# A change to a kernel

A Trainium2 kernel in raw Bass. Each change is traced through the code before it is run; then its result is given, and at the end why.

## The inputs

From the reference program:

~~~python
D_MODEL = 1024
BATCH = 1
SEQ = 512
DEPTH = 1
N_HEADS = 8
HEAD_DIM = 64
ATTN_WIDTH = N_HEADS * HEAD_DIM
IDX_HEADS = 4
IDX_DIM = 64
TOPK_MAX = 256
Q_BLOCK = 128
POOL_WINDOWS = (2, 4, 8, 16)
POOL_GROUPS = 4
POOL_GROUP_DIM = 128
POOL_WIDTH = POOL_GROUPS * POOL_GROUP_DIM
D_FF = 2816
CONV_WIDTH = 3
EPS = 1e-6
N_MOD = 6
IN_SIZES = (ATTN_WIDTH, ATTN_WIDTH, ATTN_WIDTH,
            IDX_HEADS * IDX_DIM, IDX_DIM, IDX_HEADS,
            POOL_WIDTH,
            D_MODEL, D_MODEL)
IN_TOTAL = sum(IN_SIZES)
kernel_name = "hybrid_dsa_pool_convffn_block"
_drawn_inputs = setup_inputs
def setup_inputs(seed: int = 0) -> dict:
    key = jax.random.key(seed)
    ks = jax.random.split(key, 20)
    f = jnp.float32
    D = D_MODEL
    nrm = lambda k, shape, fan: jax.random.normal(k, shape, f) * (fan ** -0.5)
    return {
        "x": jax.random.normal(ks[0], (BATCH, SEQ, D), f),
        "c": jax.random.normal(ks[1], (BATCH, D), f),
        "w_ada": nrm(ks[2], (DEPTH, D, N_MOD * D), D) * 0.5,
        "b_ada": jax.random.normal(ks[3], (DEPTH, N_MOD * D), f) * 0.02,
        "norm1_g": 1.0 + 0.05 * jax.random.normal(ks[4], (DEPTH, D), f),
        "w_in": nrm(ks[5], (DEPTH, D, IN_TOTAL), D),
        "q_norm_g": 1.0 + 0.05 * jax.random.normal(ks[6], (DEPTH, HEAD_DIM), f),
        "k_norm_g": 1.0 + 0.05 * jax.random.normal(ks[7], (DEPTH, HEAD_DIM), f),
        "w_attn_br": nrm(ks[8], (DEPTH, ATTN_WIDTH, D), ATTN_WIDTH),
        "w_pool_grp": nrm(ks[9], (DEPTH, POOL_GROUPS, POOL_GROUP_DIM, POOL_GROUP_DIM), POOL_GROUP_DIM),
        "pool_scale": 1.0 + 0.1 * jax.random.normal(ks[10], (DEPTH, POOL_WIDTH), f),
        "w_pool_br": nrm(ks[11], (DEPTH, POOL_WIDTH, D), POOL_WIDTH),
        "w_out": nrm(ks[12], (DEPTH, D, D), D),
        "norm2_g": 1.0 + 0.05 * jax.random.normal(ks[13], (DEPTH, D), f),
        "w_up": nrm(ks[14], (DEPTH, D, 2 * D_FF), D),
        "conv_w": nrm(ks[15], (DEPTH, CONV_WIDTH, 2 * D_FF), CONV_WIDTH),
        "conv_b": jax.random.normal(ks[16], (DEPTH, 2 * D_FF), f) * 0.02,
        "w_down": nrm(ks[17], (DEPTH, D_FF, D), D_FF),
    }
def setup_inputs(seed=0):
    import zlib
    import numpy as np
    out = dict(_drawn_inputs(seed))
    spreads = {}
    factors = {'norm1_g': 3.005,
     'q_norm_g': 8.0,
     'k_norm_g': 8.0,
     'pool_scale': 3.569,
     'norm2_g': 3.736,
     'conv_b': 8.0}
    for name, (base, spread) in spreads.items():
        noise = np.random.default_rng([zlib.crc32(name.encode()), seed]).standard_normal(out[name].shape)
        drawn = base * np.exp(spread * noise) if base else spread * noise
        out[name] = __import__('jax').numpy.asarray(drawn.astype(out[name].dtype))
    for name, factor in factors.items():
        out[name] = (out[name] * factor).astype(out[name].dtype)
    return out
~~~

## The kernel

This version passes the check below. Parts that the changes do not touch are left out, as marked.

~~~python
from contextlib import ExitStack
import concourse.bass as bass
from concourse import mybir
F32 = mybir.dt.float32
F32R = mybir.dt.float32r
ALU = mybir.AluOpType
ACT = mybir.ActivationFunctionType
AX_X = mybir.AxisListType.X
P = 128
S, D, FF = 512, 1024, 2816
H, HD = 8, 64
IH = 4
TOPK = 128
TAPS = 3
EPS = 1e-6
NT = S // P
KD = D // P
KA = H * HD // P
KF = FF // P
NPAIR = H // 2
# ... lines 21 to 23 left out
C_Q, C_K, C_V, C_QI, C_KI = 0, 512, 1024, 1536, 1792
C_U = C_KI + HD + IH
C_GA, C_GP = C_U + 512, C_U + 512 + D
# ... lines 27 to 31 left out
NSTAGE = 3
NRING = 3
NBANK = 3
def slope(h):
    return 2.0 ** (-8.0 * (h + 1) / H)
def offset(i):
    return i * (i + 1) // 2 * P
NPAIRS = offset(NT)
# ... lines 40 to 46 stand in the diff
    return range(IH * (n - 1), IH * n) if n else ()
# ... lines 48 to 57 stand in the diff
        self.units = []
        self.unit = {}
        self.chunk = {}
        self.bank = []
        self.before = []
        self.drains = []
        self.last_use = []
        self.item_of = []
        self.mods = KD
    def mod(self, j, q):
# ... lines 68 to 70 left out
    def load(self, w, columns, k0, k1, names):
        self.items.append(("w", w, columns, k0, k1))
        for part, name in enumerate(names):
            self.units.append((k1 - k0, part))
            self.item_of.append(len(self.items) - 1)
            if name is not None:
                self.unit[name] = len(self.units) - 1
        self.last_use.append(("unit", len(self.units)))
# ... lines 79 to 85 stand in the diff
            self.chunk[name] = n
            self.drains.append(drain)
    def group(self, g):
        self.units.append((1, g))
        self.item_of.append(None)
        self.unit["mg", g] = len(self.units) - 1
        self.opens((("mg", g), "dve"))
    def pair(self, w, kind, m, c0, nk, drain):
        self.load(w, (c0 + m * P,), 0, nk, [(kind, m), (kind, m + 1)])
        self.opens(((kind, m), drain), ((kind, m + 1), drain))
def schedule():
    s = Schedule()
# ... lines 98 to 138 stand in the diff
    for m in range(KF):
        s.load("up", (m * P, FF + m * P), 0, KD, [("ua", m), ("ub", m)])
# ... lines 141 to 148 left out
def build_layer(nc, x, c, w_ada, b_ada, norm1_g, w_in, q_norm_g, k_norm_g, w_attn_br, w_pool_grp, pool_scale,
                w_pool_br, w_out, norm2_g, w_up, conv_w, conv_b, w_down, out):
    sch = schedule()
    drained_count = []
    so_far = {"act": 0, "dve": 0}
    for who in sch.drains:
# ... lines 155 to 166 left out
    with ExitStack() as ctx:
# ... lines 168 to 179 left out
        ident = place("ident", [P, P], F32)
# ... lines 181 to 186 left out
        mod = place("mod", [P, 6 * KD], F32)
        gs = place("gs", [P, 2, KD], F32)
        invn = place("invn", [P, PAD], F32)
        stat = place("stat", [P, 3, NT * 2 * H], F32)
        tstat = place("tstat", [P, 4, NT], F32)
        alibi = place("alibi", [P, NT * H], F32)
# ... lines 193 to 199 left out
        hT = place("hT", [P, 2, KD, S], F32R)
# ... lines 201 to 203 left out
        def arena(name, shape, dt, kb):
            return place(name, shape, dt, base + int(kb * K1))
# ... lines 206 to 210 left out
        ada_first = [[place(f"ada{q}_{j}", [P, 2, D], F32,
                            hT_at + n * 8 * K1 if n < 4 else base + (36, 44, 52, 64)[n - 4] * K1)
                      for j, n in enumerate((2 * q, 2 * q + 1))] for q in range(KD // 2)]
        qT = arena("qT", [P, 2, KA, S], F32R, 0)
# ... lines 215 to 233 stand in the diff
        pmean = [arena(f"pmean{n}", [P, S], F32, 72.25 + 2 * n) for n in range(2)]
        pooled = [arena(f"pooled{n}", [P, 2, S], F32R, (103, 80)[n]) for n in range(2)]
        mix = arena("mix", [P, 2, KA, S], F32R, 48)
        ypool = arena("ypool", [P, KD, S], F32, 64)
        pT = arena("pT", [P, 2, 2, S], F32R, 80)
        logit = arena("logit", [P, 2, S], F32, 93)
        prob = arena("prob", [P, 2, S], F32, 97)
        macc = arena("macc", [P, D], F32, 103)
# ... lines 242 to 252 stand in the diff
        ost = arena("ost", [P, 2, NT, P], F32, 96)
        banks = [ctx.enter_context(nc.psum_tensor(f"bank{n}", [P, S], F32)) for n in range(8)]
        SC, PT, OB = banks[3:5], banks[5:7], banks[7]
        HEADS = (OB, banks[2])
        def sem(name):
            return ctx.enter_context(nc.semaphore(name))
# ... lines 259 to 261 left out
        ada_last_in = [sem(f"ada_last_in{q}") for q in range(KD // 2)]
# ... lines 263 to 267 left out
        high = sem("high")
        low = sem("low")
        used = sem("used")
        drained = {"act": sem("drained_act"), "dve": sem("drained_dve")}
# ... lines 272 to 286 left out
        mod_first = sem("mod_first")
        mod_row = sem("mod_row")
        mod_turn = sem("mod_turn")
        mod_col = sem("mod_col")
        mod_ok = sem("mod_ok")
# ... lines 292 to 295 left out
        sq_used = sem("sq_used")
        qk_mean = sem("qk_mean")
        qk_root = sem("qk_root")
        qk_inv = sem("qk_inv")
        kroot_ok = sem("kroot_ok")
        kroot_t = sem("kroot_t")
# ... lines 302 to 318 left out
        p_ok = sem("p_ok")
# ... lines 320 to 332 left out
        pair_lo = sem("pair_lo")
        m_ok = sem("m_ok")
        m_hi = sem("m_hi")
        m_lo = sem("m_lo")
# ... lines 337 to 348 left out
            def did(self, ins, signal=None):
                signal = self.step if signal is None else signal
                self.n[id(signal)] = self.n.get(id(signal), 0) + 1
                ins.then_inc(signal, 1)
                self.last = (signal, self.n[id(signal)])
                return self.last
# ... lines 355 to 357 left out
        def bank(name):
            return banks[sch.bank[sch.chunk[name]]]
# ... lines 360 to 364 left out
        def await_bank(eng, name):
            before = sch.before[sch.chunk[name]]
            if before is not None:
                who, n = drained_count[before]
                eng.wait_ge(drained[who], n)
        landed = []
        slot_total = [0] * NSTAGE
        for n, item in enumerate(sch.items):
# ... lines 373 to 391 left out
        def _(sp):
# ... lines 393 to 416 left out
            def load_last(q):
                sp.dma_start(ada_last[q][:, :, :], ada[:, 2 * q:2 * q + 2, 5 * D:6 * D]
                             ).then_inc(ada_last_in[q], 16)
# ... lines 420 to 427 left out
            for r, src in ((V_Q, q_norm_g), (V_K, k_norm_g)):
                for half in range(2):
                    sp.dma_start(rows[r:r + 1, 0, half * HD:(half + 1) * HD], src).then_inc(rows_in, 16)
            load_first(1, 0)
            taps = conv_w[0].rearrange("j (m p) -> (j m) p", p=P)
            sp.dma_start(rows[:, 1, :], taps[0:P, :]).then_inc(rows_in, 16)
            sp.dma_start(rows[0:TAPS * 2 * KF - P, 2, :], taps[P:TAPS * 2 * KF, :]).then_inc(rows_in, 16)
            sp.dma_start(rows[TAPS * 2 * KF - P:(TAPS + 1) * 2 * KF - P, 2, :],
                         conv_b[0].rearrange("(m p) -> m p", p=P)).then_inc(rows_in, 16)
            sp.dma_start(wgrp[:, :, :], w_pool_grp[0].rearrange("g c d -> c g d")).then_inc(wgrp_in, 16)
            for q in range(1, KD // 2):
                for j in range(2):
# ... lines 440 to 453 stand in the diff
                sp.dma_start(out_v[:, :, m * P:(m + 1) * P], ost[:, m % 2, :, :]).then_inc(stored[m % 2], 16)
            for n in range(2):
                sp.wait_ge(stored[n], 16 * (KD // 2))
        @block.gpsimd
        def _(pool):
            pool.memset(ident[:, :], 0.0).then_inc(consts, 1)
            pool.memset(cap[:, :], -TAKEN_BELOW).then_inc(consts, 1)
# ... lines 461 to 488 left out
            def window_sums(g):
# ... lines 490 to 496 left out
                while have < WINDOWS[g]:
# ... lines 498 to 508 left out
                    src, have = dst, 2 * have
            def pooled_low(g):
                pool.wait_ge(p_hi, g + 1)
                pool.tensor_tensor(pooled[g % 2][:, 1, :], pmean[g % 2][:, :], pooled[g % 2][:, 0, :].bitcast(F32),
                                   ALU.subtract).then_inc(p_lo, 1)
            def k_low(m):
                pool.wait_ge(k_hi, m + 1)
                pool.tensor_tensor(kT[:, 1, m, :], knorm[:, m % 2, :], kT[:, 0, m, :].bitcast(F32),
                                   ALU.subtract).then_inc(k_lo, 1)
            def through(name):
                low_parts(sch.unit[name] + 1)
            def mod_rows(j, q):
# ... lines 521 to 527 stand in the diff
                    row = stage[:, item % NSTAGE, r * D:(r + 1) * D]
                    c_k = csil[:, k:k + 1].to_broadcast([P, D])
                    pool.wait_ge(mod_sum, KD * (j - 1) + k)
                    if k == 0:
                        pool.tensor_tensor(macc[:, :], row, c_k, ALU.mult).then_inc(mod_sum, 1)
                    else:
                        pool.tensor_tensor(row, row, c_k, ALU.mult).then_inc(mod_term, 1)
                        pool.wait_ge(mod_term, k)
# ... lines 536 to 563 stand in the diff
            me = Progress(act, act_step)
            made = [0]
            def high_parts(upto):
                while made[0] < min(upto, len(sch.units)):
# ... lines 568 to 570 left out
                    else:
                        await_item(act, sch.item_of[n])
# ... lines 573 to 577 left out
            def chunk(name):
                await_chunk(act, name)
                high_parts(sch.unit[name] + 1 + NRING)
# ... lines 581 to 626 left out
            def squared(n, name):
                if n >= 2:
                    act.wait_ge(sq_used, n - 1)
                me.did(act.activation(sq[:, n % 2, :], bank(name)[:, :], ACT.Square), sq_ok)
# ... lines 631 to 638 left out
            def v_high(m):
                act.wait_ge(v_t, m + 1)
                me.did(act.activation(vS[:, :, 0, 2 * m:2 * m + 2, :],
                                      PT[m % 2][:, :].rearrange("p (t h d) -> p t h d", t=NT, h=2), ACT.Copy), v_hi)
            def v_raw(m):
                chunk(("v", m))
                if m >= 2:
                    act.wait_ge(v_t, m - 1)
                me.did(act.activation(vraw[:, m % 2, :], bank(("v", m))[:, :], ACT.Copy), drained["act"])
            def mixed(g):
                name = ("mg", g)
                chunk(name)
                me.did(act.activation(mix[:, 0, g, :], bank(name)[:, :], ACT.Copy,
                                      scale=vec[:, V_POOL + g:V_POOL + g + 1]), part_hi)
            def k_spread(m):
# ... lines 654 to 663 stand in the diff
                me.did(act.activation(kT[:, 0, m, :], knorm[:, m % 2, :], ACT.Copy), k_hi)
            def u_raw(g):
                chunk(("u", g))
                if g >= 2:
                    act.wait_ge(p_ok, g - 1)
                me.did(act.activation(u[g % 2][:, PAD:PAD + S], bank(("u", g))[:, :], ACT.Copy), drained["act"])
            def pooled_high(g):
                act.wait_ge(p_ok, g + 1)
# ... lines 672 to 709 stand in the diff
                n = (i + 1) * P
# ... lines 711 to 714 left out
                me.did(act.activation(logit[:, t % 2, 0:n], dsel[:, offset(i):offset(i + 1)], ACT.Copy,
                                      scale=alibi[:, i * H + h:i * H + h + 1]), linear)
# ... lines 717 to 725 stand in the diff
                    act.wait_ge(pv_ok, 2 * NT * (m + 1))
                    me.did(act.activation(qT[:, 0, m, :], HEADS[m % 2][:, :], ACT.Copy), pair_hi)
# ... lines 728 to 739 left out
                if 2 <= t < STEPS + 2:
                    n = (step_of(t - 2)[1] + 1) * P
                    act.wait_ge(prob_t, t - 1)
                    if t == 2:
                        act.wait_ge(k_lo, KA)
                    if t >= 4:
# ... lines 746 to 771 stand in the diff
                if m >= 2:
# ... lines 773 to 775 left out
                    me.did(act.activation(tstat[:, 2, 0:1], ones[:, 0:1], ACT.Sqrt))
# ... lines 777 to 785 stand in the diff
                me.did(act.activation(y[:, m % 2, :], bank((kind, m))[:, :], ACT.Identity,
                                      bias=conv[:, TAPS * 2 * KF + col:TAPS * 2 * KF + col + 1],
                                      scale=conv[:, (TAPS - 1) * 2 * KF + col:(TAPS - 1) * 2 * KF + col + 1]), y_tap)
# ... lines 789 to 811 left out
        def _(dve):
# ... lines 813 to 824 left out
            def mod_row_of(j, k):
                q, r = divmod(k, 2)
                if j == 1:
# ... lines 828 to 833 stand in the diff
                        await_item(dve, item)
                    row = stage[:, item % NSTAGE, r * D:(r + 1) * D]
# ... lines 836 to 839 left out
                else:
                    dve.wait_ge(mod_sum, KD * (j - 1) + k)
                    me.did(dve.scalar_tensor_tensor(out=macc[:, :], in0=row, scalar=csil[:, k:k + 1],
                                                    in1=macc[:, :], op0=ALU.mult, op1=ALU.add), mod_sum)
            def mod_rows(j, q):
# ... lines 845 to 853 stand in the diff
                me.did(dve.tensor_tensor(mod[:, j * KD:(j + 1) * KD], src,
                                         vec[:, V_ADA + j * KD:V_ADA + (j + 1) * KD], ALU.add), mod_ok)
# ... lines 856 to 947 left out
            def v_low(m):
                dve.wait_ge(v_hi, m + 1)
                low_of(vS[:, :, 1, 2 * m:2 * m + 2, :], PT[m % 2][:, :].rearrange("p (t h d) -> p t h d", t=NT, h=2),
                       vS[:, :, 0, 2 * m:2 * m + 2, :], v_lo)
            def mixed(g):
                dve.wait_ge(part_hi, 4 + KA + g + 1)
                me.did(dve.scalar_tensor_tensor(out=mix[:, 1, g, :], in0=bank(("mg", g))[:, :],
                                                scalar=vec[:, V_POOL + g:V_POOL + g + 1], in1=mix[:, 0, g, :].bitcast(F32),
                                                op0=ALU.mult, op1=ALU.subtract), drained["dve"])
# ... lines 957 to 970 left out
            def k_normed(m):
                dve.wait_ge(kroot_t, m + 1)
# ... lines 973 to 980 left out
            top_rounds(2)
# ... lines 982 to 998 stand in the diff
                me.did(dve.tensor_scalar(dsel[:, offset(i):offset(i + 1)], row_of(work, i), TAKEN_BELOW, BIG,
                                         ALU.is_gt, ALU.mult))
            me.settle()
# ... lines 1002 to 1017 stand in the diff
                    n = (i + 1) * P
# ... lines 1019 to 1033 left out
                if 2 <= t < STEPS + 2:
                    n = (step_of(t - 2)[1] + 1) * P
                    dve.wait_ge(pt_hi, t - 1)
                    low_of(pT[:, t % 2, 1, 0:n], PT[t % 2][:, 0:n], pT[:, t % 2, 0, 0:n], pt_lo)
                if t >= 11 and t % (2 * NT) == 3:
# ... lines 1039 to 1046 stand in the diff
                    await_chunk(dve, name)
                    dve.wait_ge(drained["act"], drained_count[sch.chunk["gp", m]][1])
                    me.did(dve.scalar_tensor_tensor(out=ypool[:, m, :], in0=ypool[:, m, :], scalar=1.0,
                                                    in1=bank(name)[:, :], op0=ALU.add, op1=ALU.mult),
                           drained["dve"])
# ... lines 1052 to 1057 left out
            for m in range(KD):
                if m % 2 == 0:
                    mod_rows(3, m // 2)
                await_chunk(dve, ("ab", m))
# ... lines 1062 to 1068 stand in the diff
                if m:
                    merged_low(m - 1)
            merged_low(KD - 1)
            mod_vector(3)
            for m in range(KD):
                if m % 2 == 0:
                    mod_rows(4, m // 2)
                await_chunk(dve, ("wo", m))
                me.did(dve.scalar_tensor_tensor(out=xT[:, m, :], in0=bank(("wo", m))[:, :],
                                                scalar=mod[:, 2 * KD + m:2 * KD + m + 1], in1=xT[:, m, :],
                                                op0=ALU.mult, op1=ALU.add), drained["dve"])
# ... lines 1080 to 1086 left out
            def first_taps(kind, m, y):
                col = m if kind == "ua" else KF + m
                dve.wait_ge(y_tap, 2 * m + (1 if kind == "ua" else 2))
                for back in (1, 2):
# ... lines 1091 to 1093 left out
                    me.did(dve.scalar_tensor_tensor(out=y[:, m % 2, back:], in0=bank((kind, m))[:, 0:S - back],
                                                    scalar=w, in1=y[:, m % 2, back:], op0=ALU.mult, op1=ALU.add),
                           drained["dve"] if back == 2 else None)
# ... lines 1097 to 1099 left out
            for m in range(KF):
                first_taps("ua", m, ya)
                if m:
                    gu_low(m - 1)
                first_taps("ub", m, yb)
# ... lines 1105 to 1111 stand in the diff
                await_chunk(dve, ("dn", m))
                me.did(dve.scalar_tensor_tensor(out=xT[:, m, :], in0=bank(("dn", m))[:, :],
                                                scalar=mod[:, 5 * KD + m:5 * KD + m + 1], in1=xT[:, m, :],
                                                op0=ALU.mult, op1=ALU.add), drained["dve"])
        @block.tensor
        def _(pe):
            def high_products(n, out_bank, rhs, k0=0, first=True, ks=None):
                hi = unit_split(n, 0)
                pe.wait_ge(high, n + 1)
                for k in ks or range(sch.units[n][0]):
                    for part in range(2):
                        pe.matmul(out_bank[:, :], hi[:, k, :], rhs[:, part, k0 + k, :],
                                  start=first and k == 0 and part == 0, stop=False)
            def low_products(n, out_bank, rhs, k0=0, last=True, ks=None):
                nk = sch.units[n][0]
                lo = unit_split(n, 1)
                pe.wait_ge(low, n + 1)
                for k in ks or range(nk):
                    mm = pe.matmul(out_bank[:, :], lo[:, k, :], rhs[:, 0, k0 + k, :], start=False,
                                   stop=last and k == nk - 1)
                    if k == nk - 1:
                        mm.then_inc(used, 1)
            def product(name, rhs):
                await_bank(pe, name)
                high_products(sch.unit[name], bank(name), rhs)
                low_products(sch.unit[name], bank(name), rhs)
# ... lines 1138 to 1165 left out
            def spread_roots(which):
                pe.wait_ge(diag_ok, NT * (which + 1))
                for t in range(NT):
                    mm = pe.matmul(SC[0][:, t * P:(t + 1) * P], ones[:, :], diag[:, t, :], start=True, stop=True)
                mm.then_inc(root_b, 1)
            def row_products(q, rows_q, out_banks):
                for k in (2 * q, 2 * q + 1):
                    for half in range(2):
                        mm = pe.matmul(out_banks[half][0:1, :], csil[:, k:k + 1],
                                       rows_q[:, k % 2, half * S:(half + 1) * S], start=k == 0, stop=k == KD - 1)
                if q == KD // 2 - 1:
                    mm.then_inc(mod_first, 1)
            def row_turn(row, out_bank, n):
                pe.wait_ge(mod_row, 2 * n)
                for k in range(KD):
                    mm = pe.matmul(out_bank[:, k:k + 1], row[:, k * P:(k + 1) * P], ones[0:1, 0:1],
                                   start=True, stop=True)
                mm.then_inc(mod_turn, 1)
# ... lines 1184 to 1227 left out
            def squares(n):
                pe.wait_ge(sq_ok, n + 1)
                if n == 0:
                    pe.wait_ge(wi_ok, 1)
                for t in range(NT):
                    mm = pe.matmul(OB[:, t * 2 * H + 2 * n:t * 2 * H + 2 * n + 2], sq[:, n % 2, t * P:(t + 1) * P],
                                   halves[:, :], start=True, stop=True)
                mm.then_inc(sq_used, 1)
# ... lines 1236 to 1248 left out
            def v_turn(m):
                pe.wait_ge(drained["act"], drained_count[sch.chunk["v", m]][1])
                if m >= 2:
                    pe.wait_ge(v_lo, m - 1)
                for t in range(NT):
                    mm = pe.transpose(PT[m % 2][:, t * P:(t + 1) * P], vraw[:, m % 2, t * P:(t + 1) * P], ident[:, :])
                mm.then_inc(v_t, 1)
            def k_turn(m):
                pe.wait_ge(kroot_ok, m + 1)
# ... lines 1258 to 1264 stand in the diff
                product(("mg", g), pooled[g % 2][:, :, :].rearrange("p a (k n) -> p a k n", k=1))
            product(("u", 0), hT)
# ... lines 1267 to 1291 stand in the diff
                    h, i = step_of(t)
                    r = slice((h % 2) * HD, (h % 2 + 1) * HD)
                    if t % (2 * NT) == 0:
                        pe.wait_ge(k_lo, h // 2 + 1)
                    if t < 2:
                        pe.wait_ge(kn_ok, KA)
                    else:
                        pe.wait_ge(logit_ok, t - 1)
                    for a, b in THREE:
                        mm = pe.matmul(SC[t % 2][:, 0:(i + 1) * P], qT[r, a, h // 2, i * P:(i + 1) * P],
                                       kT[r, b, h // 2, 0:(i + 1) * P], start=(a, b) == (0, 0), stop=a == 1)
                    mm.then_inc(score, 1)
                if 2 <= t < STEPS + 2:
# ... lines 1305 to 1308 left out
                    for j in range(i + 1):
                        mm = pe.transpose(PT[t % 2][:, j * P:(j + 1) * P], prob[:, t % 2, j * P:(j + 1) * P],
                                          ident[:, :])
                    mm.then_inc(prob_t, 1)
                if filler(t):
                    name, part = filler(t)
                    if part == "high":
                        await_bank(pe, name)
                    (high_products if part == "high" else low_products)(
                        sch.unit[name], bank(name), mix if name[0] == "pb" else hT)
                if 3 <= t < STEPS + 3:
                    h, i = step_of(t - 3)
                    pe.wait_ge(pt_lo, t - 2)
# ... lines 1322 to 1328 stand in the diff
                    for j in range(i + 1):
                        for a, b in THREE:
                            v = vS[:, j, a, 2 * pair:2 * pair + 2, :].rearrange("p h d -> p (h d)")
                            mm = pe.matmul(HEADS[pair % 2][0:m, i * P:(i + 1) * P], v[:, 0:m],
# ... lines 1333 to 1378 stand in the diff
                    pe.wait_ge(out_ok, m - 1)
                for t in range(NT):
                    mm = pe.transpose(PT[m % 2][:, t * P:(t + 1) * P], xT[:, m, t * P:(t + 1) * P], ident[:, :])
                mm.then_inc(out_t, 1)
# ... lines 1383 to 1400 left out
def kernel(**inputs):
# ... lines 1402 to 1407 left out
    for name in _INS:
        a = _np.ascontiguousarray(inputs[name])
        arrays[f"in_{name}_dram"] = a
        args.append(nc.dram_tensor(f"in_{name}_dram", a.shape, _mybir.dt.from_np(a.dtype), kind="ExternalInput").ap())
    for i, (shape, dtype) in enumerate(_OUTS):
        dt = _mybir.dt.from_np(_np.dtype(dtype))
        args.append(nc.dram_tensor(f"out_{i}_dram", shape, dt, kind="ExternalOutput").ap())
# ... lines 1415 to 1418 left out
~~~

## The check

Each version is built for the chip and then run in the instruction-level simulator with its race detector on. The run must end, and the outputs must be finite and agree with the reference within bounds. A version can fail by a data race, a semaphore race, a deadlock, NaN or inf, wrong values, a read of memory that it has not written, or a refusal by the build. The simulator fills memory that was never written with NaN and refuses most reads of bytes that still belong to an earlier tile. The race detector takes semaphore waits and drains, with what follows from them, as order. Queue order serves between TensorE's matmuls and transposes, except in the row-tile case below; on another engine it does not order a compute instruction's write after an earlier compute instruction's read, whatever the distance. It also counts as data races, when nothing orders them, two engines on one PSUM bank and 32-partition quadrant, reads included; two matmuls from different row tiles of one tiling mode into one bank and quadrant; and two Pool instructions in which different Q7 cores both read or both write the same 16 partitions, the cores being counted from each operand's start partition. A wait on an engine's compute instruction covers its earlier compute instructions. Most reads of SBUF or PSUM bytes last written under another tensor's name are refused, padding included.

## Change 1, to the kernel above

~~~diff
--- before.py
+++ after.py
@@ -40,7 +40,8 @@
 STEPS = NT * H
 SLOTS = STEPS + 4
 ORDER = (0, 3, 1, 2)
-FILLERS = (("gp", 0), ("gp", 1), ("pb", 0), ("gp", 2), ("pb", 1), ("gp", 3), ("pb", 2), ("pb", 3))
+FILLERS = tuple((kind, m + n) for kind, m in (("gp", 2), ("pb", 0), ("gp", 4), ("pb", 2), ("gp", 6), ("pb", 4),
+                                              ("pb", 6), ("ga", 0), ("ga", 2)) for n in range(2))
 MC, WC = 480, NT * 2 * H
 ROW_LOADS = 11
 def index_steps(n):
@@ -48,10 +49,7 @@
 def step_of(t):
     return t // NT ^ 1, ORDER[t % NT]
 def filler(t):
-    if t >= STEPS:
-        return ("ga", (t - STEPS) // 2), "low" if t % 2 else "high"
-    kind, p = FILLERS[t // 4]
-    return (kind, 2 * p + t // 2 % 2), "low" if t % 2 else "high"
+    return FILLERS[t // 2], "low" if t % 2 else "high"
 class Schedule:
     def __init__(self):
         self.items = []
@@ -79,7 +77,7 @@
     def opens(self, *named):
         for name, drain in named:
             n = len(self.chunk)
-            banks = NBANK - 1 if name[0] in ("gp", "pb") or name in (("mg", NT - 1), ("ga", 0), ("ga", 1)) else NBANK
+            banks = NBANK - 1 if name in FILLERS else NBANK
             b = (self.bank[-1] + 1) % banks if n else 0
             self.before.append(max((k for k in range(n) if self.bank[k] == b), default=None))
             self.bank.append(b)
@@ -98,41 +96,38 @@
     s.pair("in", "qi", 0, C_QI, KD, "dve")
     s.load("in", (C_KI,), 0, KD, [("kw", 0)])
     s.opens((("kw", 0), "dve"))
-    for kind, c0 in (("q", C_Q), ("u", C_U), ("k", C_K)):
+    for kind, c0 in (("q", C_Q), ("u", C_U), ("v", C_V)):
         for m in range(0, KA, 2):
             s.pair("in", kind, m, c0, KD, "dve" if kind == "q" else "act")
-    for m in range(KA):
-        if m % 2 == 0:
-            s.items.append(("w", "in", (C_V + m * P,), 0, KD))
-            s.last_use.append(None)
-            staged = len(s.items) - 1
-        s.units.append((KD, m % 2))
-        s.item_of.append(staged)
-        s.unit["v", m] = len(s.units) - 1
-        s.opens((("v", m), "act"))
-        if m % 2:
-            s.last_use[staged] = ("unit", len(s.units))
-        if m:
-            s.group(m - 1)
-    for n, (kind, p) in enumerate(FILLERS):
-        if kind == "gp":
-            s.items.append(("w", "in", (C_GP + 2 * p * P,), 0, KD))
-            for half in range(2):
-                s.units.append((KD, half))
-                s.item_of.append(len(s.items) - 1)
-                s.unit["gp", 2 * p + half] = len(s.units) - 1
-                s.opens((("gp", 2 * p + half), "act"))
-                if n == 0 and half == 0:
-                    s.group(NT - 1)
-            s.last_use.append(("unit", len(s.units)))
+    for kind, c0, n in (("k", C_K, KA), ("gp", C_GP, 2)):
+        for m in range(n):
+            if m % 2 == 0:
+                s.items.append(("w", "in", (c0 + m * P,), 0, KD))
+                s.last_use.append(None)
+            s.units.append((KD, m % 2))
+            s.item_of.append(len(s.items) - 1)
+            s.unit[kind, m] = len(s.units) - 1
+            s.opens(((kind, m), "act"))
+            if m % 2:
+                s.last_use[-1] = ("unit", len(s.units))
+            if (kind, m) != ("gp", 1):
+                if kind == "gp":
+                    s.group(KA - 1)
+                elif m < KA - 1:
+                    s.group(m)
+    columns = {"gp": C_GP, "ga": C_GA, "pb": 0, "ab": 0}
+    for n, (kind, m) in enumerate(FILLERS[::2]):
+        if kind == "pb":
+            s.pair("pb", "pb", m, 0, KA, "dve")
         else:
-            s.pair("pb", "pb", 2 * p, 0, KA, "dve")
+            s.pair("in", kind, m, columns[kind], KD, "act")
         if n % 2:
             s.mod(2, n // 2)
     for p in range(KD // 2):
-        s.pair("in", "ga", 2 * p, C_GA, KD, "act")
+        s.pair("ab", "ab", 2 * p, 0, KA, "dve")
         s.mod(3, p)
-        s.pair("ab", "ab", 2 * p, 0, KA, "dve")
+        if 2 * p + 4 < KD:
+            s.pair("in", "ga", 2 * p + 4, C_GA, KD, "act")
     for p in range(KD // 2):
         s.pair("out", "wo", 2 * p, 0, KD, "dve")
         s.mod(4, p)
@@ -215,19 +210,19 @@
         kT = arena("kT", [P, 2, KA, S], F32R, 16)
         vS = arena("vS", [P, NT, 2, H, HD], F32R, 32)
         kraw = arena("kraw", [P, KA, S], F32, 24)
-        sq = arena("sq", [P, 2, S], F32, 56)
+        sq = arena("sq", [P, 2, S], F32, 84)
         dist = arena("dist", [P, S], F32, 78)
         wgrp = arena("wgrp", [P, KA, P], F32, 62)
         qiT = arena("qiT", [P, 2, 2, S], F32R, 64)
         kiT = arena("kiT", [P, 2, S], F32R, 72)
         vraw = arena("vraw", [P, 2, S], F32, 93)
-        wiT = arena("wiT", [P, S], F32, 84)
-        cap = arena("cap", [P, P], F32, 86.5)
+        wiT = arena("wiT", [P, S], F32, 97)
+        cap = arena("cap", [P, P], F32, 60)
         dsel = arena("dsel", [P, NPAIRS], F32, 88)
         iscore = arena("iscore", [P, NPAIRS - P], F32, 93)
         work = arena("work", [P, NPAIRS - P], F32, 97.5)
         relu = arena("relu", [P, 2, S], F32, 102)
-        kroot = arena("kroot", [P, 2, S], F32, 64)
+        kroot = arena("kroot", [P, KA, S], F32, 16)
         knorm = arena("knorm", [P, 2, S], F32, 84)
         u = [arena(f"u{n}", [P, PAD + S], F32, 64 + 2.0625 * n) for n in range(2)]
         wsum = [arena(f"wsum{n}", [P, PAD + S], F32, 68.125 + 2.0625 * n) for n in range(2)]
@@ -242,11 +237,10 @@
         nrm = arena("nrm", [P, 2, S], F32, 97)
         diag = arena("diag", [P, NT, P], F32, 101)
         merged = arena("merged", [P, 2, KD, S], F32R, 16)
-        tga = arena("tga", [P, 2, S], F32, 88)
+        tga = arena("tga", [P, 4, S], F32, 48)
         msum = arena("msum", [P, 2, S], F32, 84)
         sq2 = arena("sq2", [P, 2, S], F32, 80)
-        ada_last = [arena(f"ada_last{q}", [P, 2, D], F32, (48, 56, 0, 8)[q]) for q in range(KD // 2)]
-        mrow_last = arena("mrow_last", [1, D], F32, 84)
+        ada_last = [arena(f"ada_last{q}", [P, 2, D], F32, (20, 28, 36, 72)[q]) for q in range(KD // 2)]
         guT = arena("guT", [P, 2, KF, S], F32R, 0)
         ya = arena("ya", [P, 2, S], F32, 88)
         yb = arena("yb", [P, 2, S], F32, 92)
@@ -440,14 +434,10 @@
                     if (q, j) != (1, 0):
                         load_first(q, j)
             for n, item in enumerate(sch.items):
-                if item == ("mod", 3, 1):
-                    sp.wait_ge(used, sch.unit["pb", KD - 1] + 1)
-                    load_last(0)
-                    load_last(1)
-                if item == ("mod", 4, 1):
-                    sp.wait_ge(used, sch.unit["ab", KD - 1] + 1)
-                    load_last(2)
-                    load_last(3)
+                if item[:3] == ("w", "up", (3 * P, FF + 3 * P)):
+                    sp.wait_ge(used, sch.unit["wo", KD - 1] + 1)
+                    for q in range(KD // 2):
+                        load_last(q)
                 load_item(n)
             for m in range(KD):
                 sp.wait_ge(out_ok, m + 1)
@@ -521,7 +511,7 @@
                 item = sch.items.index(("mod", j, q))
                 await_item(pool, item)
                 if q == 0:
-                    pool.wait_ge(used, sch.unit["mg", 2] + 1)
+                    pool.wait_ge(used, sch.unit["mg", KA - 2] + 1)
                     pool.wait_ge(mod_col, j - 1)
                 for r in range(2):
                     k = 2 * q + r
@@ -536,28 +526,28 @@
                         pool.tensor_tensor(macc[:, :], macc[:, :], row, ALU.add).then_inc(mod_sum, 1)
             through(("u", 3))
             window_sums(0)
-            through(("k", 0))
+            through(("v", 0))
             window_sums(1)
             pooled_low(0)
-            through(("k", 1))
+            through(("v", 1))
             window_sums(2)
-            through(("k", 2))
+            through(("v", 2))
             pooled_low(1)
             window_sums(3)
             through(("mg", 1))
+            through(("k", 2))
             pooled_low(2)
+            through(("k", 3))
+            pooled_low(3)
+            through(("gp", 1))
             k_low(0)
-            through(("v", 3))
-            k_low(1)
-            through(("mg", 2))
-            through(("gp", 0))
-            pooled_low(3)
-            k_low(2)
-            k_low(3)
-            for n, (kind, p) in enumerate(FILLERS):
-                through((kind, 2 * p + 1))
-                if n % 2:
-                    mod_rows(2, n // 2)
+            through(("gp", 2))
+            for m in range(1, KA):
+                k_low(m)
+            for n, name in enumerate(FILLERS):
+                through(name)
+                if n % 4 == 3:
+                    mod_rows(2, n // 4)
             low_parts(len(sch.units))
         @block.scalar
         def _(act):
@@ -654,10 +644,7 @@
                 src = stat[:, 2, :].rearrange("p (t h) -> p t h", h=2 * H)[:, :, H + 2 * m:H + 2 * m + 2]
                 if m == 0:
                     act.wait_ge(qk_inv, 1)
-                    act.wait_ge(p_ok, KA)
-                if m >= 2:
-                    act.wait_ge(kroot_t, m - 1)
-                me.did(act.activation(kroot[:, m % 2, :].rearrange("p (t h d) -> p t h d", t=NT, h=2),
+                me.did(act.activation(kroot[:, m, :].rearrange("p (t h d) -> p t h d", t=NT, h=2),
                                       src.unsqueeze(3).to_broadcast([P, NT, 2, HD]), ACT.Copy), kroot_ok)
             def k_high(m):
                 act.wait_ge(kn_ok, m + 1)
@@ -672,38 +659,46 @@
                 if g >= 2:
                     act.wait_ge(used, sch.unit["mg", g - 2] + 1)
                 me.did(act.activation(pooled[g % 2][:, 0, :], pmean[g % 2][:, :], ACT.Copy), p_hi)
+            def k_raw(m):
+                chunk(("k", m))
+                squared(KA + m, ("k", m))
+                me.did(act.activation(kraw[:, m, :], bank(("k", m))[:, :], ACT.Copy), drained["act"])
+            def pool_gate(m):
+                chunk(("gp", m))
+                me.did(act.activation(ypool[:, m, :], bank(("gp", m))[:, :], ACT.Tanh, scale=0.5), drained["act"])
             u_raw(0)
             u_raw(1)
             pooled_high(0)
             u_raw(2)
             u_raw(3)
             pooled_high(1)
-            for m in range(KA):
-                chunk(("k", m))
-                squared(KA + m, ("k", m))
-                me.did(act.activation(kraw[:, m, :], bank(("k", m))[:, :], ACT.Copy), drained["act"])
             v_raw(0)
+            v_raw(1)
+            v_high(0)
+            v_raw(2)
+            v_high(1)
+            v_raw(3)
+            v_high(2)
+            k_raw(0)
+            v_high(3)
+            mixed(0)
+            pooled_high(2)
+            k_raw(1)
+            mixed(1)
+            pooled_high(3)
+            k_raw(2)
+            mixed(2)
+            k_raw(3)
             act.wait_ge(qk_mean, 1)
             me.did(act.activation(stat[:, 1, :], stat[:, 0, :], ACT.Sqrt), qk_root)
-            v_raw(1)
-            mixed(0)
-            k_spread(0)
-            k_spread(1)
-            pooled_high(2)
-            v_raw(2)
+            for m in range(KA):
+                k_spread(m)
+            pool_gate(0)
+            mixed(KA - 1)
             k_high(0)
-            v_high(0)
             k_high(1)
-            mixed(1)
-            pooled_high(3)
-            k_spread(2)
-            v_raw(3)
-            v_high(1)
+            pool_gate(1)
             k_high(2)
-            k_spread(3)
-            mixed(2)
-            v_high(2)
-            v_high(3)
             k_high(3)
             def alibi_terms(t):
                 h, i = step_of(t)
@@ -717,9 +712,11 @@
             alibi_terms(0)
             def gate(n):
                 chunk(("ga", n))
-                if n >= 2:
-                    act.wait_ge(m_ok, n - 1)
-                me.did(act.activation(tga[:, n % 2, :], bank(("ga", n))[:, :], ACT.Tanh, scale=0.5), drained["act"])
+                if n == 0:
+                    act.wait_ge(used, sch.unit["pb", KD - 1] + 1)
+                if n >= 4:
+                    act.wait_ge(m_ok, n - 3)
+                me.did(act.activation(tga[:, n % 4, :], bank(("ga", n))[:, :], ACT.Tanh, scale=0.5), drained["act"])
             for t in range(SLOTS):
                 if t >= 11 and t % (2 * NT) == 3:
                     m = t // (2 * NT) - 1
@@ -746,26 +743,24 @@
                         act.wait_ge(pv_ok, t - 3)
                     me.did(act.activation(pT[:, t % 2, 0, 0:n], PT[t % 2][:, 0:n], ACT.Copy), pt_hi)
                 if t and filler(t - 1)[1] == "low":
-                    name = filler(t - 1)[0]
-                    chunk(name)
-                    if name[0] == "gp":
-                        me.did(act.activation(ypool[:, name[1], :], bank(name)[:, :], ACT.Tanh, scale=0.5),
-                               drained["act"])
-                    if name[0] == "ga":
-                        gate(name[1])
-                if t == 2:
-                    mixed(KA - 1)
-            gate(1)
+                    kind, m = filler(t - 1)[0]
+                    if kind == "gp":
+                        pool_gate(m)
+                    if kind == "ga":
+                        gate(m)
+                    if kind == "pb":
+                        chunk((kind, m))
+            gate(3)
             def merged_high(m):
                 act.wait_ge(m_ok, m + 1)
                 me.did(act.activation(merged[:, 0, m, :], msum[:, m % 2, :], ACT.Copy, scale=0.5), m_hi)
             for m in range(0, KD, 2):
-                if m:
-                    gate(m)
-                    gate(m + 1)
                 for n in (m, m + 1):
                     chunk(("ab", n))
                     merged_high(n)
+                if m + 4 < KD:
+                    gate(m + 4)
+                    gate(m + 5)
             for m in range(KD):
                 chunk(("wo", m))
                 await_drained(act, ("wo", m))
@@ -777,9 +772,6 @@
             act.wait_ge(mean_ok, 2)
             me.did(act.activation(tstat[:, 2, :], tstat[:, 1, :], ACT.Sqrt), root_ok)
             h_high(1, 3)
-            for half, row_bank in enumerate((SC[1], PT[1])):
-                act.wait_ge(mod_first, 2)
-                me.did(act.activation(mrow_last[:, half * S:(half + 1) * S], row_bank[0:1, :], ACT.Copy), mod_row)
             def last_tap(kind, m, y):
                 col = m if kind == "ua" else KF + m
                 chunk((kind, m))
@@ -828,6 +820,10 @@
                     if r == 0:
                         dve.wait_ge(ada_in[q][j], 16)
                     row = ada_first[q][j][:, r, :]
+                elif j == 5:
+                    if r == 0:
+                        dve.wait_ge(ada_last_in[q], 16)
+                    row = ada_last[q][:, r, :]
                 else:
                     item = sch.items.index(("mod", j, q))
                     if r == 0:
@@ -845,9 +841,9 @@
                 mod_row_of(j, 2 * q)
                 mod_row_of(j, 2 * q + 1)
             def mod_vector(j):
-                if j in (0, 5):
-                    dve.wait_ge(mod_turn, 1 if j == 0 else 2)
-                    src = (banks[2] if j == 0 else PT[0])[:, 0:KD]
+                if j == 0:
+                    dve.wait_ge(mod_turn, 1)
+                    src = banks[2][:, 0:KD]
                 else:
                     dve.wait_ge(mod_col, j)
                     src = (OB if j == 1 else PT[0])[:, MC:MC + KD]
@@ -982,17 +978,13 @@
             pool_mean(2)
             top_rounds(2)
             pool_mean(3)
-            top_rounds(4)
-            dve.wait_ge(sq_used, 2 * KA)
-            me.did(dve.tensor_scalar(stat[:, 0, :], OB[:, 0:NT * 2 * H], 1.0 / HD, EPS, ALU.mult, ALU.add), qk_mean)
-            top_rounds(1)
-            dve.wait_ge(qk_root, 1)
-            me.did(dve.reciprocal(stat[:, 2, :], stat[:, 1, :]), qk_inv)
-            for h in range(H):
-                me.did(dve.tensor_scalar(alibi[:, :].rearrange("p (t h) -> p h t", h=H)[:, h, :],
-                                         stat[:, 1, :].rearrange("p (t h) -> p h t", h=2 * H)[:, h, :],
-                                         -slope(h), None, ALU.mult))
-            mixed(0)
+            for m in range(3):
+                top_rounds(1)
+                v_low(m)
+            v_low(3)
+            for m in range(2):
+                top_rounds(1)
+                mixed(m)
             top_rounds(TOPK // 8 - rounds[0])
             me.settle()
             for i in range(1, NT):
@@ -1002,16 +994,20 @@
             for i in range(1, NT):
                 me.did(dve.tensor_tensor(dsel[:, offset(i):offset(i + 1)], dsel[:, offset(i):offset(i + 1)],
                                          dist[:, (NT - 1 - i) * P:S], ALU.add), sel_ok)
+            mixed(2)
+            dve.wait_ge(sq_used, 2 * KA)
+            me.did(dve.tensor_scalar(stat[:, 0, :], OB[:, 0:NT * 2 * H], 1.0 / HD, EPS, ALU.mult, ALU.add), qk_mean)
+            dve.wait_ge(qk_root, 1)
+            me.did(dve.reciprocal(stat[:, 2, :], stat[:, 1, :]), qk_inv)
+            for h in range(H):
+                me.did(dve.tensor_scalar(alibi[:, :].rearrange("p (t h) -> p h t", h=H)[:, h, :],
+                                         stat[:, 1, :].rearrange("p (t h) -> p h t", h=2 * H)[:, h, :],
+                                         -slope(h), None, ALU.mult))
             k_normed(0)
             k_normed(1)
-            v_low(0)
-            mixed(1)
-            v_low(1)
+            mixed(KA - 1)
             k_normed(2)
-            mixed(2)
-            v_low(2)
             k_normed(3)
-            v_low(3)
             for t in range(SLOTS):
                 if t < STEPS:
                     h, i = step_of(t)
@@ -1039,8 +1035,6 @@
                     m = t // (2 * NT) - 1
                     dve.wait_ge(pair_hi, m + 1)
                     low_of(qT[:, 1, m, :], HEADS[m % 2][:, :], qT[:, 0, m, :], pair_lo)
-                if t == 2:
-                    mixed(KA - 1)
                 if t and filler(t - 1)[1] == "low" and filler(t - 1)[0][0] == "pb":
                     name = filler(t - 1)[0]
                     m = name[1]
@@ -1062,7 +1056,7 @@
                 dve.wait_ge(drained["act"], drained_count[sch.chunk["ga", m]][1])
                 if m >= 2:
                     dve.wait_ge(m_lo, m - 1)
-                me.did(dve.scalar_tensor_tensor(out=msum[:, m % 2, :], in0=tga[:, m % 2, :], scalar=1.0,
+                me.did(dve.scalar_tensor_tensor(out=msum[:, m % 2, :], in0=tga[:, m % 4, :], scalar=1.0,
                                                 in1=bank(("ab", m))[:, :], op0=ALU.add, op1=ALU.mult), drained["dve"])
                 me.settle()
                 me.did(dve.tensor_tensor(msum[:, m % 2, :], msum[:, m % 2, :], ypool[:, m, :], ALU.add), m_ok)
@@ -1105,7 +1099,9 @@
                 dve.wait_ge(silu_ok, m + 1)
                 me.settle()
                 me.did(dve.tensor_tensor(ya[:, m % 2, :], ya[:, m % 2, :], yb[:, m % 2, :], ALU.mult), g_ok)
-                if m == 2:
+                if 4 <= m < 4 + KD // 2:
+                    mod_rows(5, (m - 1) % (KD // 2))
+                if m == 4 + KD // 2:
                     mod_vector(5)
             gu_low(KF - 1)
             for m in range(KD):
@@ -1258,7 +1254,7 @@
                 if m >= 2:
                     pe.wait_ge(kn_ok, m - 1)
                 for t in range(NT):
-                    mm = pe.transpose(SC[m % 2][:, t * P:(t + 1) * P], kroot[:, m % 2, t * P:(t + 1) * P], ident[:, :])
+                    mm = pe.transpose(SC[m % 2][:, t * P:(t + 1) * P], kroot[:, m, t * P:(t + 1) * P], ident[:, :])
                 mm.then_inc(kroot_t, 1)
             def group(g):
                 pe.wait_ge(p_lo, g + 1)
@@ -1267,25 +1263,27 @@
             squares(KA - 1)
             for g in range(1, KA):
                 product(("u", g), hT)
-            for m in range(KA):
+            product(("v", 0), hT)
+            for m in range(1, KA):
+                product(("v", m), hT)
+                v_turn(m - 1)
+            product(("k", 0), hT)
+            v_turn(KA - 1)
+            for m in range(1, KA):
+                group(m - 1)
                 product(("k", m), hT)
-                if m:
-                    squares(KA + m - 1)
-            product(("v", 0), hT)
+                squares(KA + m - 1)
+            await_bank(pe, ("gp", 0))
+            high_products(sch.unit["gp", 0], bank(("gp", 0)), hT)
             squares(2 * KA - 1)
-            product(("v", 1), hT)
-            group(0)
-            product(("v", 2), hT)
+            low_products(sch.unit["gp", 0], bank(("gp", 0)), hT)
+            group(KA - 1)
+            await_bank(pe, ("gp", 1))
+            high_products(sch.unit["gp", 1], bank(("gp", 1)), hT)
             k_turn(0)
             k_turn(1)
-            v_turn(0)
-            group(1)
-            product(("v", 3), hT)
-            v_turn(1)
+            low_products(sch.unit["gp", 1], bank(("gp", 1)), hT)
             k_turn(2)
-            group(2)
-            v_turn(2)
-            v_turn(3)
             k_turn(3)
             for t in range(SLOTS):
                 if t < STEPS:
@@ -1322,7 +1320,7 @@
                     pair, m = h // 2, P if h % 2 else HD
                     if (t - 3) % (2 * NT) == 0:
                         if pair == 1:
-                            who, n = drained_count[max(k for k in range(sch.chunk["gp", 0]) if sch.bank[k] == 2)]
+                            who, n = drained_count[max(k for k in range(sch.chunk[FILLERS[0]]) if sch.bank[k] == 2)]
                             pe.wait_ge(drained[who], n)
                         if pair > 1:
                             pe.wait_ge(pair_lo, pair - 1)
@@ -1333,46 +1331,49 @@
                                            pT[:, (t - 1) % 2, b, j * P:(j + 1) * P],
                                            start=j == 0 and (a, b) == (0, 0), stop=j == i and a == 1)
                     mm.then_inc(pv_ok, 1)
-                if t == 1:
-                    group(KA - 1)
             mod_columns(2)
+            pe.wait_ge(pair_lo, NPAIR)
             for m in range(0, KD, 2):
                 for n in (m, m + 1):
-                    if m:
+                    product(("ab", n), qT)
+                if m + 4 < KD:
+                    for n in (m + 4, m + 5):
                         product(("ga", n), hT)
-                if m == 0:
-                    pe.wait_ge(pair_lo, NPAIR)
-                for n in (m, m + 1):
-                    product(("ab", n), qT)
             def token_squares(m):
                 pe.wait_ge(x2_sq, m + 1)
                 for t in range(NT):
                     mm = pe.matmul(OB[:, m * NT + t:m * NT + t + 1], sq2[:, m % 2, t * P:(t + 1) * P], ones[:, 0:1],
                                    start=True, stop=True)
                 mm.then_inc(x2_sum, 1)
+            def keep_clock(n):
+                for _ in range(n):
+                    pe.matmul(PT[1][:, :], qT[:, 0, 0, 0:P], qT[:, 0, 1, :], start=True, stop=True)
+            first = ("wo", 0)
+            await_bank(pe, first)
+            for ks in (range(KD - 1), range(KD - 1, KD)):
+                pe.wait_ge(m_lo, ks.stop)
+                high_products(sch.unit[first], bank(first), merged, ks=ks)
+                low_products(sch.unit[first], bank(first), merged, ks=ks)
             mod_columns(3)
-            pe.wait_ge(m_lo, KD)
             for m in range(KD):
-                product(("wo", m), merged)
+                if m:
+                    product(("wo", m), merged)
                 if m:
                     token_squares(m - 1)
             mod_columns(4)
-            for q in range(KD // 2):
-                pe.wait_ge(ada_last_in[q], 16)
-                row_products(q, ada_last[q], (SC[1], PT[1]))
-                if q == 0:
-                    token_squares(KD - 1)
-                if q == 2:
-                    spread_roots(1)
+            keep_clock(6)
+            token_squares(KD - 1)
+            keep_clock(12)
+            spread_roots(1)
+            keep_clock(6)
             for m in range(KF):
                 if m == 0:
                     first_products((("ua", 0), ("ub", 0)), 1)
                 else:
                     product(("ua", m), hT)
                     product(("ub", m), hT)
-                if m == 1:
-                    pe.wait_ge(mod_ok, 5)
-                    row_turn(mrow_last, PT[0], 2)
+                if m == 4 + KD // 2:
+                    mod_columns(5)
             def out_turn(m):
                 pe.wait_ge(drained["dve"], drained_count[sch.chunk["dn", m]][1])
                 if m >= 2:
~~~

### Trace

1. Hunks in order.
- FILLERS becomes 18 (kind, m) names; `filler(t)` indexes `FILLERS[t // 2]`; `opens` keeps two banks for those names.
- schedule(): v moves before k, groups interleave with k and gp, and ga/ab order changes.
- Arena: sq 84, wiT 97, cap 60, kroot [P,KA,S] at 16, tga four slots at 48, ada_last at 20/28/36/72; mrow_last removed.
- SP: all four `load_last` go before up tile 3.
- Pool: the through/low order, `mod_rows(2, n // 4)`.
- ACT: kroot one slot per m, k_raw, pool_gate, new v/k/mixed order, gate on four slots, mrow_last copies removed.
- DVE: `mod_row_of` gains j == 5 from ada_last; `mod_vector` for 5 waits mod_col; top_rounds reordered; `mod_rows(5, (m - 1) % (KD // 2))` in the up loop.
- PE: new product order, split wo 0, keep_clock on PT[1], `mod_columns(5)` instead of row_products and row_turn.

2. Filler bounds. STEPS = 32 and SLOTS = 36, so t // 2 runs 0 to 17, and FILLERS has 9 pairs times 2 = 18 names. Index 17 is ("ga", 3). In ACT, `filler(t - 1)` at t = 35 gives t - 1 = 34, which is part "high", and the trailing `gate(3)` takes ga 3. The counts agree. Pool's `mod_rows(2, n // 4)` fires at n = 3, 7, 11, 15, giving q = 0..3, matching the schedule's `s.mod(2, n // 2)` at pair n = 1, 3, 5, 7.

3. kroot, 8 KiB at 16 to 24, against kT. kT part 0 covers 16 to 24 and part 1 24 to 32, where kraw lies. Does `k_high(m)` overwrite kroot[m] before PE reads it? It waits `kn_ok, m + 1`; DVE's `k_normed` waits `kroot_t, m + 1`, and k_turn(m) is the only kroot[m] reader. k_low(m) writes kT[1, m] over kraw[m] after `k_hi`, itself after k_normed. The order holds on the lines printed.

4. sq and knorm share 84 to 88. DVE waits `sq_used, 2 * KA` before the reciprocal and before k_normed, so every PE read of sq is over. wiT at 97 to 99 meets iscore's end and work; the lines that read wiT and first write those two are left out, so nothing is charged there.

5. tga at 48 to 56 lies on mix part 0. `gate(0)` waits `used, sch.unit["pb", KD - 1] + 1`, and the low products of pb 7, last readers of mix[:, 0], come before that increment on PE. For gate(4), `m_ok, n - 3` = 1 says msum 0 is finished, so tga[0] is free; gate(7) waits 4, the read of slot 3. That closes.

6. Does cap at 60 to 60.5 collide with mix? mix part 1, g = 2 is 60 to 62, written by DVE `mixed(2)`, which now stands after the last use of the top rounds' data on the printed lines. The cap readers are left out, though no printed line places one later.

7. ada_last. The bytes 20 to 44 lie in merged (16 to 48), and 72 to 80 in ypool. SP waits `used` for wo 7; those products read all of merged, and merged was made from msum, which followed the ypool reads. Item up 3 exists, since its tuple begins ("w", "up", (3 * P, FF + 3 * P)). guT hi m = 10..21 lies at 20 to 44 and lo m = 14..17 at 72 to 80; the reads are at m = 4..7, earlier. Sound in placement.

8. keep_clock writes PT[1] and reads qT. The last DVE read of PT[1] precedes pt_lo waits already passed on PE. guT's writes over qT come from ua/ub products queued after it. No conflict shows.

9. Now the DVE rows for j = 5. The loop is `if 4 <= m < 4 + KD // 2: mod_rows(5, (m - 1) % (KD // 2))`, with KD // 2 = 4. By hand:
- m = 4: 3 % 4 = 3, so k = 6, 7.
- m = 5: 4 % 4 = 0, so k = 0, 1.
- m = 6: q = 1, k = 2, 3.
- m = 7: q = 2, k = 4, 5.

The order is 3, 0, 1, 2. Does anything need k ascending? The printed else branch runs `dve.wait_ge(mod_sum, KD * (j - 1) + k)` and then adds into macc, signalling mod_sum once.

10. The mod_sum count. j = 1 gives 8. Pool's j = 2 waits `KD * (j - 1) + k` = 8 + k and signals once per k, reaching 16. DVE's j = 3 waits 16 + k and j = 4 waits 24 + k, ending at 32. At m = 4, k = 6 asks for 32 + 6 = 38, while the count is 32.

The remaining increments for j = 5 belong to this same DVE queue, behind the wait. Pool increments mod_sum only for j = 2, and no ACT, PE or SP line printed touches it. The branch head in lines 836 to 839 is left out, but Pool's twin tests `k == 0`, and a wait of KD * (j - 1) + k with j = 1, k = 1 asks for 1, which only a k = 0 start supplies. So k = 6 takes the else branch.

11. Consequence. The `await ada_last_in[3]` at r == 0 is met, then DVE stops at mod_sum >= 38. `gu_low` and further ua/ub drains stop; PE waits for banks and ACT for `g_ok`. Engines are unsynchronised except by semaphores, so nothing else can release the queue.

12. Remaining: `mod_columns(5)` on PE after m = 8 would wait for macc, never reached. `mod_vector(5)` reads PT[0] after `mod_col` 5, consistent otherwise.

13. Weighing. The possible hazards of steps 4 and 6 rest on unseen lines and are not shown. The wait for 38 with a count of 32 is met on every schedule, so the forecast is a hang on the DVE queue at m = 4 of the up loop. Had the order been harmless, the k = 0 start would in any case have dropped the terms of k = 6 and 7.

Verdict before the run: it deadlocks (chance of passing: 4 in 100).

### Result

The version deadlocked.

~~~text
DeadlockException: Deadlock detected!
simulate(): machine quiescent with 13 timeline(s) still parked — deadlock:
  Core 0: DVE waits for an instruction of its own.
  Core 0: DVE is stuck at I-3147 (TensorScalarPtr, kernel.py:838): mod_sum (Sem141) is 32 and must be >= 38. DVE I-3147 (TensorScalarPtr, kernel.py:838) would add 1, but DVE is stuck at it; 7 more instructions would add to it.
  Core 0: PE is stuck at I-6105 (EventSemaphore, just before kernel.py:1119): drained_dve (Sem126) is 45 and must be >= 46. DVE I-3153 (TensorScalarPtr, kernel.py:1088) would add 1, but comes 3 instructions after I-3147, where DVE is stuck; 41 more instructions would add to it.
  Core 0: ACT is stuck at I-1751 (Activation, kernel.py:792): drain
~~~

## Trying a fix

Steps 9 to 11 found it: `(m - 1) % (KD // 2)` makes q = 3 at m = 4, so `mod_row_of(5, 6)` asks 38 of `mod_sum`, which stands at 32, and I-3147 itself would add the next 1. The rows must run from q = 0 upward.

~~~diff
--- before.py
+++ after.py
@@ -1101,5 +1101,5 @@
                 me.did(dve.tensor_tensor(ya[:, m % 2, :], ya[:, m % 2, :], yb[:, m % 2, :], ALU.mult), g_ok)
                 if 4 <= m < 4 + KD // 2:
-                    mod_rows(5, (m - 1) % (KD // 2))
+                    mod_rows(5, m - 4)
                 if m == 4 + KD // 2:
                     mod_vector(5)
~~~

With q = 0, 1, 2, 3 at m = 4 to 7, k runs 0 to 7, the waits ask 32 to 39 and the count ends at 40, before `mod_columns(5)` and `mod_vector(5)` at m = 8. The reads of `ada_last` still precede guT's high tile 10 and low tile 14, which reach those bytes. The left-out `k == 0` branch and `mod_columns` are likely general in j. A second fault hidden by the stop, near `keep_clock` or the moved tiles, is the remaining risk. Chance of passing: 88 in 100.

The patched version passed the check.

The run confirms that ascending rows let `mod_sum` reach the end and that no second fault shows in the simulator; the patched version was not run on a chip. The patch cures the fault, adds no order and gives up no part of the change. The forecast's "the waits ask 32 to 39" is printed only for 33 to 39: what k = 0 waits for stands in left-out lines, and so do the branch and the body of `mod_columns`, both called "likely general in j".

## Why change 1 failed

The rule is that a wait on a running count can be met only by increments that do not stand behind it. It comes from the code's count, `KD * (j - 1) + k`, and the run with q ascending agrees.

Before the change no such wait existed for j = 5: PE summed those rows with `row_products` from `ada_last`, and the DVE rows for j = 3 and 4 came as `m // 2`, in ascending order.

A chip would hang too (not run): the PSUM page of the Trainium skill calls the VectorE queue strict FIFO, so nothing behind the wait can pass it.

The trace in hindsight. Steps 9 and 10 decided it. Recounted, one clause is wrong, in step 11: "ACT for `g_ok`" does not match the message, whose ACT entry, though cut, gives a reason that begins with "drain".

Step 10 inferred the k = 0 branch, which is left out, from Pool's twin and the count; the message confirms the wait. Steps 4 and 6 left wiT and cap open because their readers are left out. The patched version keeps both placements and passed, so no fault shows there in the simulator. Step 13's dropped terms for k = 6 and 7 were not run.

To carry over. When a change reorders the trips of a loop whose steps wait on a running count, compute each trip's wait in the new order and ask what can raise that semaphore by then; if the missing increments can come only from the waiting instruction itself or from those behind it in its queue, it hangs.
